# A change to a kernel

A Trainium2 kernel in Tile. Each change is traced through the code before it is run; then its result is given, and at the end why.

## The inputs

From the reference program:

~~~python
D_MODEL = 1024
BATCH = 1
SEQ = 1024
DEPTH = 1
DEC_BATCH = 8
DEC_SEQ = 8
PAST_LEN = 256
PAGE_SIZE = 128
RET_HEADS = 4
RET_DK = 128
RET_DV = 256
RET_QK = RET_HEADS * RET_DK
RET_V = RET_HEADS * RET_DV
RET_CHUNK = 128
ROPE_BASE = 10000.0
POOL_WINDOWS = (2, 4, 8, 16)
POOL_GROUPS = 4
POOL_GDIM = 128
POOL_WIDTH = POOL_GROUPS * POOL_GDIM
POOL_BUF = 15
NSA_HEADS = 8
NSA_KV_HEADS = 2
NSA_GROUP = NSA_HEADS // NSA_KV_HEADS
NSA_DH = 64
NSA_WIDTH = NSA_HEADS * NSA_DH
NSA_KV = NSA_KV_HEADS * NSA_DH
L_CMP = 32
L_SEL = 64
N_SEL = 16
WINDOW = 512
Q_BLOCK = 128
FORCE_SCORE = 1e4
N_BUCKETS = 32
MAX_DIST = 128
EPS = 1e-6
IN_SIZES = (RET_QK, RET_QK, RET_V, RET_V,
            POOL_WIDTH, POOL_WIDTH,
            NSA_WIDTH, NSA_KV, NSA_KV, NSA_KV, NSA_KV, NSA_KV, NSA_KV, 3 * NSA_HEADS, NSA_WIDTH,
            3 * D_MODEL)
D_IN = sum(IN_SIZES)
kernel_name = "hybrid_retention_pool_nsa_decoder_step"
~~~

The reference program's inputs, by name, type and shape:

~~~text
x_prompt: float32 [1, 1024, 1024]
x_sample: float32 [8, 8, 1024]
state_ret: float32 [1, 8, 4, 128, 256]
state_pool: float32 [1, 8, 15, 512]
cache_win: float32 [1, 8, 256, 2, 2, 64]
cache_cmp: float32 [1, 20, 128, 2, 2, 64]
cache_sel: float32 [1, 20, 128, 2, 2, 64]
page_table: int32 [8, 2]
norm_gain: float32 [1, 1024]
w_in: float32 [1, 1024, 8984]
w_pool: float32 [1, 4, 128, 128]
pool_scale: float32 [1, 512]
pe_cmp: float32 [1, 32, 2, 2, 64]
w_ck: float32 [1, 64, 64]
w_cv: float32 [1, 64, 64]
w_br_a: float32 [1, 1024, 1024]
w_br_b: float32 [1, 512, 1024]
w_br_c: float32 [1, 512, 1024]
w_out: float32 [1, 1024, 1024]
rel_bias: float32 [32, 8]
final_gain: float32 [1024]
~~~

## The kernel

This version passes the check below. Parts that the changes do not touch are left out, as marked.

~~~python
import math
from contextlib import ExitStack
import numpy as np
import concourse.bass as bass
import concourse.tile as tile
from concourse import mybir
F32 = mybir.dt.float32
F16 = mybir.dt.float16
BF16 = mybir.dt.bfloat16
I32 = mybir.dt.int32
AF = mybir.ActivationFunctionType
ALU = mybir.AluOpType
PSUM = bass.MemoryType.PSUM
DRAM = bass.MemoryType.DRAM
P = 128
NTOK = 1088
NT = 9
# ... lines 18 to 25 left out
IWS = 1.0 / 64.0
# ... lines 27 to 32 left out
C_NQ = 4096
# ... lines 34 to 41 left out
def shape_constants():
# ... lines 43 to 45 left out
    a4 = np.zeros((P, 4), f32)
# ... lines 47 to 87 left out
class Kern:
# ... lines 89 to 96 left out
    def nm(self, s):
        self.n += 1
        return f"{s}_{self.n}"
    def pool(self, es, name, bufs=1, space=None, side=None):
        kw = {"reuse_waits": "tile"}
        if space is not None:
            kw["space"] = space
        if side is not None:
            kw["side"] = side
        return es.enter_context(self.tc.tile_pool(name=name, bufs=bufs, **kw))
    def run(self):
# ... lines 108 to 110 left out
        with ExitStack() as es:
            self.kvstore(es)
            with ExitStack() as e1:
                self.phase_kv(e1)
            rp = self.pool(right, "gate", side="right")
# ... lines 116 to 123 left out
        with ExitStack() as eo:
            self.smc = self.pool(eo, "smc")
            with ExitStack() as es:
                self.retention(es, self.pool(es, "rps", bufs=1, space=PSUM))
# ... lines 128 to 135 stand in the diff
            self.post(self)
    def wsplit(self, hi, lo, raw):
        nc = self.nc
        nc.scalar.activation(hi, raw, AF.Copy, scale=WS)
        nc.vector.scalar_tensor_tensor(lo, raw, WS, hi, op0=ALU.mult, op1=ALU.subtract)
# ... lines 141 to 153 left out
    def load_t(self, pool, cols, tag, bufs):
        nc = self.nc
        n = sum(x[1] for x in cols)
        hi = pool.tile([P, 8, n], F16, tag=tag + "h", name=self.nm(tag + "h"), bufs=bufs)
        lo = pool.tile([P, 8, n], F16, tag=tag + "l", name=self.nm(tag + "l"), bufs=bufs)
        w = self.d["w_in"][0]
        for k in range(8):
            raw = self.wp.tile([P, 1024], F32, tag="raw", name=self.nm("raw"), bufs=3)
            o = 0
            for c0, m in cols:
                nc.sync.dma_start(raw[:, o:o + m], w[k * P:(k + 1) * P, c0:c0 + m])
                o += m
            self.wsplit(hi[:, k, :], lo[:, k, :], raw[:, :n])
        return hi, lo
    def proj_t(self, out, hi, lo, t, c0, n):
        nc = self.nc
        m = self.tm(t)
        if t == 8:
            return self.cols2(out, self.xh[:, :, 1024:NTOK], self.xl[:, :, 1024:NTOK], hi, lo, c0, n)
        for k in range(8):
            xh = self.xh[:, k, t * P:t * P + m]
            xl = self.xl[:, k, t * P:t * P + m]
            nc.tensor.matmul(out, xh, hi[:, k, c0:c0 + n], start=(k == 0), stop=False)
            nc.tensor.matmul(out, xh, lo[:, k, c0:c0 + n], start=False, stop=False)
            nc.tensor.matmul(out, xl, hi[:, k, c0:c0 + n], start=False, stop=(k == 7))
    def cols2(self, out, xh, xl, hi, lo, c0, n):
        nc = self.nc
        n2 = n // 2
        for k in range(8):
            for a, b, c in ((xh, hi, 0), (xh, lo, 1), (xl, hi, 2)):
                for s in range(2):
                    cs = slice(c0 + s * n2, c0 + s * n2 + n2)
# ... lines 186 to 195 left out
    def evac(self, out, c0, ps, n, m):
        nc = self.nc
        if m == P:
            nc.scalar.activation(out[:, c0:c0 + n], ps[:, :n], AF.Copy, scale=IWS)
            return
        for s in range(2):
            nc.scalar.activation(out[:64, c0 + s * (n // 2):c0 + (s + 1) * (n // 2)], ps[s * 64:s * 64 + 64, :n // 2],
                                 AF.Copy, scale=IWS)
    @staticmethod
    def tm(t):
        return 64 if t == 8 else P
    def setup(self, es):
        nc, d = self.nc, self.d
        self.cp = self.pool(es, "const")
        self.pp = self.pool(es, "persist")
        self.wp = self.pool(es, "wpipe")
# ... lines 212 to 222 stand in the diff
        self.xl = self.pp.tile([P, 8, NTOK], F16, name="xl")
    def norm_tile(self, xp, ps, gain, t):
        nc, d = self.nc, self.d
        m = self.tm(t)
        x = xp.tile([P, 1024], F32, tag="x", name=self.nm("x"), bufs=2)
        src = d["x_sample"].rearrange("b t c -> (b t) c") if t == 8 else d["x_prompt"][0, t * P:(t + 1) * P, :]
# ... lines 229 to 234 stand in the diff
        self.rsqrt(ss[:m, 1:2], ss[:m, 0:1], 1.0 / 1024)
        nc.vector.scalar_tensor_tensor(xs[:m], x[:m], ss[:m, 1:2], gain[:m], op0=ALU.mult, op1=ALU.mult)
        for q in range(2):
            tp = ps.tile([P, 4, P], F32, tag="tk", name=self.nm("tp"), bufs=2)
            for k in range(4):
                kk = q * 4 + k
                nc.tensor.transpose(tp[:, k, :m], xs[:m, kk * P:(kk + 1) * P], self.ident[:m, :m])
            hi = self.xh[:, q * 4:q * 4 + 4, t * P:t * P + m]
            lo = self.xl[:, q * 4:q * 4 + 4, t * P:t * P + m]
            nc.scalar.copy(hi, tp[:, :, :m])
            nc.vector.tensor_tensor(lo, tp[:, :, :m], hi, op=ALU.subtract)
    def rsqrt(self, out, ss, scale):
        nc = self.nc
        m = out.shape[0]
        nc.vector.tensor_scalar(out, ss, scale, 1e-6, op0=ALU.mult, op1=ALU.add)
        nc.gpsimd.tensor_tensor(out, out, self.half[:m], op=ALU.pow)
    def kvstore(self, es):
        self.ac = self.pool(es, "attc")
        ac = self.ac
        self.kst = ac.tile([P, 8, 1024], F16, name="kst")
        self.qst = ac.tile([P, 8, 1024], F16, name="qst")
        self.vst = ac.tile([P, 8, 2, 2, 2, 64], F16, name="vst")
# ... lines 257 to 262 left out
        self.gate = ac.tile([P, 8, 24], F32, name="gate")
# ... lines 264 to 266 left out
        self.kns = pp.tile([P, 8, 64], F16, name="kns")
        self.vns = pp.tile([P, 2, 2, 64], F16, name="vns")
        self.qsts = pp.tile([P, 8, 8, 8], F16, name="qsts")
        self.gates = pp.tile([P, 4, 3], F32, name="gates")
        self.pm = pp.tile([P, 2], F32, name="pm")
# ... lines 272 to 274 left out
    def bias_tables(self, bp, ps):
# ... lines 276 to 283 left out
            pt = ps.tile([8, 512], F32, tag="pj", name=self.nm("bt"), bufs=3)
# ... lines 285 to 291 left out
        nc.vector.tensor_copy(self.idb, self.ident)
        nc.vector.memset(self.lnb, LN_PS)
        cf = bp.tile([P, 8], F32, name="cf", bufs=1)
        nc.sync.dma_start(cf, d["rel_bias"][31:32, :].broadcast_to([P, 8]))
        nc.vector.tensor_scalar(self.cfar, cf, 8.0, None, op0=ALU.mult)
        for c in range(4):
            tr = bp.tile([P, 2, 256], F32, tag="tr", name=self.nm("tr"))
            nc.sync.dma_start(tr, self.bt_ap(Y0 - 127 + 2 * c * NY, [[1, P], [NY, 2], [1, 256]]))
            nc.gpsimd.tensor_copy(self.tnear[:, 2 * c:2 * c + 2], tr[:, :, ::-1])
        nc.vector.tensor_copy(self.tcmp[:, :, 0:22], self.cfar[:, :, None].to_broadcast([P, 8, 22]))
        nc.vector.memset(self.tcmp[:, :, 32:60], NEG)
        tcr = bp.tile([P, 8, 10], F32, name="tcr", bufs=1)
        with nc.allow_non_contiguous_dma(reason="bias of compressed keys"):
# ... lines 305 to 307 left out
    def cmp_weights(self, bp, ps):
        nc, d = self.nc, self.d
        pe = bp.tile([32, 256], F32, name="pe", bufs=1)
        nc.sync.dma_start(pe, d["pe_cmp"][0].rearrange("l a g d -> l (a g d)"))
        pt = ps.tile([P, 2], F32, tag="cm", name="pmps")
        for a in range(2):
            nc.tensor.matmul(pt[:, a:a + 1], pe[:, a * P:(a + 1) * P], self.a4[:32, 0:1], start=True, stop=True)
        nc.vector.tensor_copy(self.pm, pt)
        for g in range(2):
            for r in range(2):
                nc.sync.dma_start(self.wckd[g * 64:(g + 1) * 64, r, :], d["w_ck"][0])
            nc.sync.dma_start(self.wcvd[g * 64:(g + 1) * 64, :], d["w_cv"][0])
    def bt_ap(self, off, ap):
        b = self.btab[:, :]
        return bass.AP(tensor=b.tensor, offset=b.offset + off, ap=ap)
    def phase_kv(self, es):
        nc, d = self.nc, self.d
        wk = self.pool(es, "kvw")
        kp = self.pool(es, "kvp", bufs=2)
        bp = self.pool(es, "bp", bufs=2, side="right")
        ps = self.pool(es, "kps", bufs=1, space=PSUM)
        gain = kp.tile([P, 1024], F32, name="gain", bufs=1)
# ... lines 330 to 441 stand in the diff
        for g in range(2):
            gr = slice(g * 64, g * 64 + 64)
            kc = ps.tile([P, 32], F32, tag="kc", name=self.nm("kc"))
            nc.tensor.matmul(kc, self.wckd[gr].rearrange("p a c -> p (a c)"), cmt[gr, 0, :], start=True, stop=True)
            nc.scalar.copy(self.kcst[:, g, 0, :], kc)
            nc.vector.tensor_tensor(self.kcst[:, g, 1, :], kc, self.kcst[:, g, 0, :], op=ALU.subtract)
            vc = ps.tile([P, 64], F32, tag="kc", name=self.nm("vc"))
            nc.tensor.matmul(vc, cmr[gr].rearrange("p a c -> p (a c)"), self.wcvd[gr], start=True, stop=True)
            for r in range(4):
# ... lines 451 to 456 stand in the diff
        for i in range(8):
            for g in range(2):
                for r in range(4):
# ... lines 460 to 479 left out
    def cmp_attention(self, i, sp, ps):
        nc = self.nc
        rows = slice(i * P, i * P + P)
        s = ps.tile([P, 8, 32], F32, tag="s", name=self.nm("sc"), bufs=3)
        for h in range(8):
            for hl in range(2):
                nc.tensor.matmul(s[:, h, :], self.qst[:, h, rows], self.kcst[:, h // 4, hl, :],
# ... lines 487 to 489 left out
        nc.vector.tensor_tensor(sc, s, self.tcmp[:, :, r0:r0 + 32], op=ALU.add)
# ... lines 491 to 493 left out
        nc.vector.tensor_tensor(sc, sc, st[:, 0, :, None].to_broadcast([P, 8, 32]), op=ALU.subtract)
        nc.scalar.activation(sc, sc, AF.Exp, bias=self.lnb, scale=0.125)
# ... lines 496 to 515 left out
        nc.vector.tensor_tensor(out, tmp, gate, op=ALU.mult)
    def head_scores(self, i, g, r, sp, ps):
# ... lines 518 to 529 left out
        for br in range(2):
# ... lines 531 to 536 left out
        for br in range(2):
# ... lines 538 to 548 left out
        for c in range(nfs):
# ... lines 550 to 554 left out
            src, dst = (2, 4)[c], 0 if c == nfs - 1 else 4
            self.far(s[:, 512 * c:512 * c + n], pf[:, :n], cf, st[:, src:src + 1], st[:, dst:dst + 1])
        nm = sp.tile([P, 2], F32, tag="nm", name=self.nm("nm"), bufs=4)
# ... lines 558 to 561 left out
        s, nm = sc
# ... lines 563 to 566 left out
        for br in range(2):
# ... lines 568 to 588 left out
    def head_norm(self, i, g, o, l, oc, sp):
# ... lines 590 to 593 left out
        f = l[:, 2].rearrange("p b h -> p (b h)")[:, :, None].to_broadcast([P, 8, 64])
        nc.vector.tensor_tensor(ob.rearrange("p b h c -> p (b h) c"), o.rearrange("p b h c -> p (b h) c"), f,
                                op=ALU.mult)
        nc.gpsimd.tensor_tensor(ob[:, 0], ob[:, 0], oc[:, 4 * g:4 * g + 4, :], op=ALU.add)
        nc.gpsimd.tensor_tensor(ob[:, 0], ob[:, 0], ob[:, 1], op=ALU.add)
        return ob
    def head_out(self, i, g, ob, sp, ps):
        nc = self.nc
        tp = ps.tile([P, 2, P], F32, tag="tr", name=self.nm("to"), bufs=2)
        for jj in range(2):
            nc.tensor.transpose(tp[:, jj, :], ob[:, 0, 2 * jj:2 * jj + 2, :].rearrange("p h c -> p (h c)"), self.ident)
        self.gated(self.gc, slice(2 * g, 2 * g + 2), slice(2 * i, 2 * i + 2), tp, sp)
    def gated(self, dst, js, cs, src, pool):
        nc = self.nc
        nj, ncs = js.stop - js.start, cs.stop - cs.start
        f = dst.rearrange("p j s a c -> p j s (a c)").bitcast(F32)[:, js, cs, :]
# ... lines 610 to 613 left out
        nc.scalar.copy(dst[:, js, cs, 0, :], tv)
        nc.vector.tensor_tensor(dst[:, js, cs, 1, :], tv, dst[:, js, cs, 0, :], op=ALU.subtract)
# ... lines 616 to 619 left out
    def silu_c(self, sp, dst, c0, nj, ps):
        nc = self.nc
        for j in range(nj):
            hi, lo = self.load_c(self.d["w_in"][0][:, c0 + j * P:c0 + j * P + P])
            for s0, n in KSEG:
                pj = ps.tile([P, 512], F32, tag="pj", name=self.nm("pj"), bufs=2)
                self.proj_c(pj[:, :n], hi, lo, s0, n)
                th = sp.tile([P, 384], F32, tag="th", name=self.nm("th"), bufs=1)
                nc.scalar.activation(th[:, :n], pj[:, :n], AF.Tanh, scale=1.0 / 128)
                u = sp.tile([P, 384], F32, tag="tu", name=self.nm("tu"), bufs=1)
                nc.scalar.copy(u[:, :n], pj[:, :n])
                o = dst[:, j, s0 // 64:(s0 + n) // 64, :].rearrange("p s c -> p (s c)")
                nc.gpsimd.tensor_tensor(o, th[:, :n], u[:, :n], op=ALU.mult)
# ... lines 633 to 640 stand in the diff
        idx = sc.tile([P, 16], I32, name="idx")
        self.sidx = idx
        nc.gpsimd.iota(idx, pattern=[[0, 16]], base=0, channel_multiplier=1)
        nc.vector.scalar_tensor_tensor(idx, ptab, 128, idx, op0=ALU.mult, op1=ALU.add)
        yield
# ... lines 646 to 651 left out
        with nc.allow_non_contiguous_dma(reason="bias rows by head and token"):
            for b in range(2):
                pr = slice(b * 64, b * 64 + 64)
                nc.sync.dma_start(tr[pr, 0:256], self.bt_ap(Y0 + 1, [[NY, 8], [1, 8], [1, 256]]))
                nc.sync.dma_start(tr[pr, 256:264], self.bt_ap(Y0 - 7, [[NY, 8], [1, 8], [1, 8]]))
                for h in range(8):
                    pr2 = slice(b * 64 + h * 8, b * 64 + h * 8 + 8)
                    nc.sync.dma_start(tr[pr2, 264:272], self.bt_ap(Y0 + 1 + h * NY, [[1, 8], [32, 8]]))
                yield
        nc.vector.tensor_copy(tcs, tr[:, 0:256][:, ::-1])
        for b in range(2):
            pr = slice(b * 64, b * 64 + 64)
            for tt in range(4):
                c0 = (2 * tt + b) * 8
                nc.vector.tensor_copy(tnw[pr, tt, c0:c0 + 8], tr[pr, 256:264][:, ::-1])
                nc.vector.tensor_copy(tcc[pr, tt, c0:c0 + 8], tr[pr, 264:272][:, ::-1])
            yield
        cmts = rp.tile([P, 2, 64], F32, name="cmts", bufs=1)
        raws = {}
        for c in range(17):
# ... lines 672 to 674 left out
            if c:
                raw = raws.pop(c - 1)
                cm = ps.tile([P, 2, 4], F32, tag="sa", name=self.nm("cms"), bufs=2)
                for a in range(2):
                    nc.tensor.matmul(cm[:, a], raw[:, a * P:(a + 1) * P], self.a4, start=True, stop=True)
                for a in range(2):
                    nc.vector.tensor_scalar(cmts[:, a, 4 * c - 4:4 * c], cm[:, a], self.pm[:, a:a + 1], None,
                                            op0=ALU.add)
            yield
        self.kcs = kcs = sc.tile([P, 2, 2, 64], F16, name="kcs")
        self.vcs = vcs = sc.tile([64, 2, 2, 64], F16, name="vcs")
        for g in range(2):
            gr = slice(g * 64, g * 64 + 64)
            kc = ps.tile([P, 64], F32, tag="sa", name=self.nm("kc"), bufs=2)
            nc.tensor.matmul(kc, self.wckd[gr].rearrange("p a c -> p (a c)"), cmts[gr, 0, :], start=True, stop=True)
            nc.scalar.copy(kcs[:, g, 0, :], kc)
            nc.vector.tensor_tensor(kcs[:, g, 1, :], kc, kcs[:, g, 0, :], op=ALU.subtract)
            vc = ps.tile([64, 64], F32, tag="sa", name=self.nm("vc"), bufs=2)
            nc.tensor.matmul(vc, cmts[gr, 1, :], self.wcvd[gr], start=True, stop=True)
            nc.scalar.copy(vcs[:, g, 0, :], vc)
            nc.vector.tensor_tensor(vcs[:, g, 1, :], vc, vcs[:, g, 0, :], op=ALU.subtract)
            yield
    def gather(self, out, name, c):
# ... lines 698 to 706 stand in the diff
            raws = []
            for b in range(2):
                bb = 2 * tt + b
                raw = sp.tile([P, 2, 2, 256], F32, tag="sraw", name=self.nm("sraw"), bufs=3)
                for pg in range(2):
                    self.gather(raw[:, pg, 0, :], "cache_sel", bb * 2 + pg)
                nc.gpsimd.dma_start(raw[:, :, 1, :], d["cache_win"][0, bb].rearrange("(q p) a g c -> p q (a g c)", p=P))
# ... lines 714 to 716 left out
            for b in range(2):
                kd = sp.tile([P, 2, 2, 2, 2, 2, 64], F16, tag="skd", name=self.nm("skd"))
                for pg in range(2):
                    for br in range(2):
                        kin = raws[b][:, pg, br, 0:128].rearrange("p (g c) -> p g c", c=64)
                        kin = kin[:, :, None, :].to_broadcast([P, 2, 2, 64])
                        nc.scalar.copy(kd[:, pg, br, :, 0], kin)
                        nc.vector.tensor_tensor(kd[:, pg, br, :, 1], kin, kd[:, pg, br, :, 0], op=ALU.subtract)
                vin = raws[b][:, :, :, 128:256].rearrange("p q r (g c) -> p (q r) g c", c=64)
                vo = vs[:, b].rearrange("p q r g a c -> p (q r) g a c")
                nc.scalar.copy(vo[:, :, :, 0], vin)
                nc.vector.tensor_tensor(vo[:, :, :, 1], vin, vo[:, :, :, 0], op=ALU.subtract)
                for br in range(2):
                    tk = ps.tile([P, 8, P], F16, tag="sa", name=self.nm("stk"), bufs=2)
                    for c in range(8):
                        g, hl, pg = c // 4, (c // 2) % 2, c % 2
                        nc.tensor.transpose(tk[:, c, :], kd[:, pg, br, g, hl].rearrange("p a c -> p (a c)"),
                                            self.id16)
                    o = ks[:, b, br].rearrange("p g a k -> p (g a k)")
                    i = tk.rearrange("p a k -> p (a k)")
                    if br:
                        nc.scalar.copy(o, i)
# ... lines 739 to 742 left out
            for b in range(2):
                for g in range(2):
                    r = slice(32 * (2 * b + g), 32 * (2 * b + g) + 32)
# ... lines 746 to 759 left out
            for br in range(2):
                nc.vector.tensor_tensor_reduce(out=s[:, br * 256:br * 256 + 256], in0=s1[:, br], in1=tcs, scale=1.0,
                                               scalar=LOW, op0=ALU.add, op1=ALU.max, accum_out=st[:, br:br + 1])
                nc.vector.tensor_tensor_reduce(out=s[:, 512 + br * 64:576 + br * 64], in0=s2[:, br], in1=tnw[:, tt],
                                               scale=1.0, scalar=st[:, br:br + 1], op0=ALU.add, op1=ALU.max,
# ... lines 765 to 780 left out
            for c in range(4):
                nc.tensor.transpose(ta[:, c, :], s[:, c * P:(c + 1) * P], self.ident)
            tb = ps.tile([P, 2, P], F32, tag="st", name=self.nm("tb"), bufs=1)
            nc.tensor.transpose(tb[:, 0, :], s[:, 512:640], self.ident)
            nc.tensor.transpose(tb[:64, 1, :], s[:, 640:704], self.ident)
            ph = sp.tile([P, 6, P], F16, tag="sph", name=self.nm("sph"))
            pl = sp.tile([P, 6, P], F16, tag="spl", name=self.nm("spl"))
            for dst, src in ((slice(0, 4), ta), (slice(4, 5), tb[:, 0:1])):
                nc.scalar.copy(ph[:, dst], src)
                nc.vector.tensor_tensor(pl[:, dst], src, ph[:, dst], op=ALU.subtract)
            nc.scalar.copy(ph[:64, 5], tb[:64, 1])
            nc.vector.tensor_tensor(pl[:64, 5], tb[:64, 1], ph[:64, 5], op=ALU.subtract)
            o = ps.tile([P, 2, 64], F32, tag="sb", name=self.nm("so"), bufs=2)
            for b in range(2):
                for g in range(2):
                    r = slice(32 * (2 * b + g), 32 * (2 * b + g) + 32)
                    tp = (0, r.start)
                    rhs = [vs[:, b, c % 2, c // 2, g] for c in range(4)] + [self.vns[:, g], vcs[:, g]]
# ... lines 799 to 806 left out
            nc.vector.tensor_reduce(oc[:, 0, :], o.rearrange("p a c -> p c a"), axis=mybir.AxisListType.X, op=ALU.add)
            nc.vector.tensor_copy(oc[:, 1, :], oc[:, 0, :])
            to = ps.tile([P, 2, 8, 8], F32, tag="st", name=self.nm("sto"), bufs=1)
            nc.tensor.transpose(to.rearrange("p b h t -> p (b h t)"), oc.rearrange("p a c -> p (a c)"), self.ident)
            for b in range(2):
                c0 = (2 * tt + b) * 8
                for par in range(2):
                    pr = slice(par * 64, par * 64 + 64)
                    nc.vector.scalar_tensor_tensor(gt[pr, :, c0:c0 + 8], to[pr, b, par:8:2, :], 1.0 / 128,
                                                   self.gcf()[pr, :, 16, c0:c0 + 8], op0=ALU.mult, op1=ALU.mult)
        nc.scalar.copy(self.gc[:, :, 16, 0, :], gt)
# ... lines 818 to 825 stand in the diff
        nc.sync.dma_start(rope[:, 0:8], d["c_rope"][0:1024].rearrange("(t p) a c -> p t a c", p=P))
        nc.sync.dma_start(rope[:64, 8], d["c_rope"][1024:1088])
        mt = rc.tile([P, 4, P], F32, name="mt")
        nc.sync.dma_start(mt, d["c_mt"])
# ... lines 830 to 843 left out
        load = lambda h: self.load_t(rw, [(C_RET + h * P, P), (512 + h * P, P), (1024 + h * 256, 256)], "rw", 2)
# ... lines 845 to 848 left out
        for n in range(len(steps) + 1):
            if n < len(steps):
                h, t = steps[n]
                zs[n] = ps.tile([P, 512], F32, tag="pj", name=self.nm("z"), bufs=2)
                self.proj_t(zs[n], *w[h], t, 0, 512)
                if t == 2 and h < 3:
                    w[h + 1] = load(h + 1)
            if n:
# ... lines 857 to 863 left out
                next(prep, None)
        self.wpu = self.load_c(self.d["w_in"][0][:, C_PU:C_PU + P])
        self.ret_out(rp, ps, *late)
    def ret_tile(self, rp, ps, h, t, z, env):
# ... lines 868 to 894 left out
        qh = rp.tile([P, 2, P], F16, tag="qh", name=self.nm("qh"))
        ql = rp.tile([P, 2, P], F16, tag="ql", name=self.nm("ql"))
# ... lines 897 to 907 left out
        kh = rp.tile([P, P], F16, tag="kh", name=self.nm("kh"))
        kl = rp.tile([P, P], F16, tag="kl", name=self.nm("kl"))
        tail = rv[:m, k, 1, h:h + 1]
        nc.scalar.activation(kh[:m], rot[:m, 1], AF.Copy, scale=tail)
        nc.vector.scalar_tensor_tensor(kl[:m], rot[:m, 1], tail, kh[:m], op0=ALU.mult, op1=ALU.subtract)
        o = ps.tile([P, 256], F32, tag="sb", name=self.nm("ro"), bufs=2)
        self.mm3(o[:m], (ah[:m, :m], al[:m, :m]), (vh[:m], vl[:m]), True, t == 0)
        if t < 8:
            if t:
                self.mm3(o, (qh[:, 0, :], ql[:, 0, :]), state[1:], False, True)
            self.rstate = self.ret_state(rp, ps, h, t, state, (kh, kl), (vh, vl), float(np.exp(128 * lg[h])))
        else:
            self.ret_sample(rp, ps, h, o, qm, qh, ql, (kh, kl), (vh, vl), seq16, float(np.exp(8 * lg[h])))
# ... lines 921 to 923 left out
        nc.scalar.copy(ob[:m], o[:m])
        nc.vector.tensor_scalar(st[:m, 1:2], st[:m, 0:1], c2[:m, k, h:h + 1], 1e-6, op0=ALU.mult, op1=ALU.add)
# ... lines 926 to 928 left out
    def ret_out(self, rp, ps, h, t, ob, st):
        nc = self.nc
        m = self.tm(t)
        nc.vector.tensor_scalar(ob[:m], ob[:m], st[:m, 2:3], None, op0=ALU.mult)
        to = ps.tile([P, 2, P], F32, tag="tr", name=self.nm("rto"), bufs=2)
        for a in range(2):
            nc.tensor.transpose(to[:, a, :m], ob[:m, a * P:(a + 1) * P], self.ident[:m, :m])
        self.gated(self.ga, slice(2 * h, 2 * h + 2), slice(2 * t, 2 * t + m // 64), to[:, :, :m], rp)
# ... lines 937 to 941 left out
    def ret_state(self, rp, ps, h, t, state, k, v, gd):
        nc = self.nc
        pu = ps.tile([P, 256], F32, tag="sb", name=self.nm("ru"), bufs=2)
        self.mm3(pu, k, v, True, True)
        s = rp.tile([P, 256], F32, tag="S", name=self.nm("S"))
        if state is None:
            nc.vector.tensor_copy(s, pu)
# ... lines 949 to 955 stand in the diff
        nc.scalar.copy(sh, s)
        nc.vector.tensor_tensor(sl, s, sh, op=ALU.subtract)
        return s, sh, sl
    def ret_sample(self, rp, ps, h, o, qm, qh, ql, k, v, seq16, g8):
        nc, d = self.nc, self.d
        for a, q in ((0, qh), (1, ql)):
# ... lines 962 to 964 left out
        for a in range(2):
            nc.vector.tensor_tensor(km[:, a], k[a][:64, None, :].to_broadcast([64, 8, P]),
                                    seq16[:, :, None].to_broadcast([64, 8, P]), op=ALU.mult)
        for c in range(4):
# ... lines 969 to 972 left out
            nc.scalar.copy(sh, s0)
            nc.vector.tensor_tensor(sl, s0, sh, op=ALU.subtract)
            for b in range(2):
                bb = 2 * c + b
                r = slice(bb * 64, bb * 64 + 64)
# ... lines 978 to 983 left out
            nc.vector.scalar_tensor_tensor(sn, s0, g8, pu, op0=ALU.mult, op1=ALU.add)
            nc.gpsimd.dma_start(d["o_ret_s"][0, 2 * c:2 * c + 2, h].rearrange("b k e -> k b e"), sn)
    def pooling(self, es, ps):
        nc, d = self.nc, self.d
        bp = self.pool(es, "plc")
        wp = self.pool(es, "plw", bufs=2)
        wpl = bp.tile([P, 4, P], F32, name="wpl")
        nc.sync.dma_start(wpl, d["w_pool"][0].rearrange("g c e -> c g e"))
        psc = bp.tile([P, 4], F32, name="psc")
        with nc.allow_non_contiguous_dma(reason="512 scales by channel"):
            nc.sync.dma_start(psc, d["pool_scale"][0].rearrange("(g e) -> e g", e=P))
        nc.vector.tensor_scalar(psc, psc, 1.0 / 128, None, op0=ALU.mult)
        pcnt = bp.tile([P, 4, 16], F32, name="pcnt")
        nc.sync.dma_start(pcnt, d["c_pcnt"])
        sb = bp.tile([120, 512], F32, name="sb")
        nc.sync.dma_start(sb, d["state_pool"][0].rearrange("b s c -> (b s) c"))
        op = bp.tile([15, 512], F32, name="op")
        os_ = bp.tile([120, 512], F32, name="os")
        dds = {}
# ... lines 1003 to 1008 stand in the diff
        nc.sync.dma_start(d["o_pool_s"][0].rearrange("b s c -> (b s) c"), os_)
    def pool_sums(self, g, wp, ps, pcnt, sb, op, os_):
        nc, d = self.nc, self.d
# ... lines 1012 to 1016 left out
        for s0, n in KSEG:
            pj = ps.tile([P, 512], F32, tag="pj", name=self.nm("pj"), bufs=2)
            self.proj_c(pj[:, :n], hi, lo, s0, n)
            m = min(n, 1024 - s0)
            nc.scalar.activation(ue[:, 16 + s0:16 + s0 + m], pj[:, :m], AF.Copy, scale=IWS)
            if m < n:
                nc.scalar.activation(us[:, :, 15:23], pj[:, m:n].rearrange("p (b t) -> p b t", t=8), AF.Copy,
                                     scale=IWS)
        tb = ps.tile([P, P], F32, tag="pl", name=self.nm("ptb"), bufs=1)
        nc.tensor.transpose(tb[:, :120], sb[:, g * P:(g + 1) * P], self.ident[:120, :120])
# ... lines 1027 to 1031 left out
        nc.tensor.transpose(t1[:120], tl[:, :120], self.ident)
        nc.vector.tensor_copy(os_[:, g * P:(g + 1) * P], t1[:120])
        t2 = ps.tile([P, P], F32, tag="pl", name=self.nm("pt2"), bufs=1)
        nc.tensor.transpose(t2[:15], tl[:, 120:135], self.ident)
        nc.vector.tensor_copy(op[:, g * P:(g + 1) * P], t2[:15])
        cur, curs, sh = ue, us, 1
        while sh < w:
# ... lines 1039 to 1041 left out
            nc.vector.tensor_tensor(nx[:, a:], cur[:, a:], cur[:, a - sh:1040 - sh], op=ALU.add)
            nc.vector.tensor_tensor(nxs[:, :, a:], curs[:, :, a:], curs[:, :, a - sh:23 - sh], op=ALU.add)
# ... lines 1044 to 1052 left out
    def pool_gate(self, g, wp, ps, wpl, psc, dd):
        nc, d = self.nc, self.d
        hi, lo = self.load_c(d["w_in"][0][:, C_PG + g * P:C_PG + g * P + P])
        for s0, n in KSEG:
            pj = ps.tile([P, 512], F32, tag="pj", name=self.nm("pj"), bufs=2)
# ... lines 1058 to 1069 left out
    def output(self, es, right):
        nc, d = self.nc, self.d
        mp = self.pool(es, "mrg")
        ps = self.pool(es, "ops", bufs=1, space=PSUM)
# ... lines 1074 to 1078 left out
        with ExitStack() as e:
            wk = self.pool(e, "mwk", bufs=2)
            for j in range(8):
# ... lines 1082 to 1084 left out
                for br in range(3):
# ... lines 1086 to 1094 left out
                    for si, (s0, n) in enumerate(KSEG):
# ... lines 1096 to 1099 left out
                        pb = ps.tile([P, 512], F32, tag="pb", name=self.nm("pb"), bufs=4)
# ... lines 1101 to 1106 left out
                        dst = acc[si] if br == 0 else sg
# ... lines 1108 to 1123 left out
        nc.sync.dma_start(gain, bass.AP(tensor=fg.tensor, offset=fg.offset, ap=[[0, P], [1, 1024]]))
        xsamp = d["x_sample"].rearrange("b t c -> (b t) c")
        ysamp = d["o_y_s"].rearrange("b t c -> (b t) c")
        for t in range(NT):
            m = self.tm(t)
            rows = slice(t * P, t * P + P)
# ... lines 1130 to 1152 left out
            for q in range(2):
# ... lines 1154 to 1156 left out
                dst = ysamp[:, cq] if t == 8 else d["o_y_p"][0, rows, cq]
# ... lines 1158 to 1184 left out
~~~

## The check

Each version is built for the chip and then run in the instruction-level simulator with its race detector on. The run must end, and the outputs must be finite and agree with the reference within bounds. A version can fail by a data race, a semaphore race, a deadlock, NaN or inf, wrong values, a read of memory that it has not written, or a refusal by the build. The simulator fills memory that was never written with NaN and refuses most reads of bytes that still belong to an earlier tile. Tile gives a tile its slot at its first write; tiles of one tag take their slots in the order in which the code first writes them, while other ready work may be reordered; a deadlock over slots is found when the kernel is built. The race detector takes semaphore waits and drains, with what follows from them, as order. Queue order serves between TensorE's matmuls and transposes, except in the row-tile case below; on another engine it does not order a compute instruction's write after an earlier compute instruction's read, whatever the distance. It also counts as data races, when nothing orders them, two engines on one PSUM bank and 32-partition quadrant, reads included; two matmuls from different row tiles of one tiling mode into one bank and quadrant; and two Pool instructions in which different Q7 cores both read or both write the same 16 partitions, the cores being counted from each operand's start partition. A wait on an engine's compute instruction covers its earlier compute instructions. Most reads of SBUF or PSUM bytes last written under another tensor's name are refused, padding included.

## Change 1, to the kernel above

~~~diff
--- before.py
+++ after.py
@@ -128,8 +128,11 @@
             self.gb = self.pool(right, "gbp", side="right").tile([P, 4, 17, 2, 64], F16, name="gb")
             with ExitStack() as es:
                 ps = self.pool(es, "sps", bufs=1, space=PSUM)
-                self.sample_attention(es, ps)
-                self.pooling(es, ps)
+                sp = self.pool(es, "smp", bufs=1)
+                pool = self.pooling(es, ps)
+                next(pool)
+                self.sample_attention(sp, ps)
+                next(pool, None)
         with ExitStack() as es:
             self.output(es, right)
         if self.post:
@@ -212,11 +215,8 @@
         self.dr = self.pool(es, "scratch", space=DRAM)
         cp = self.cp
         self.ident = cp.tile([P, P], F32, name="ident")
-        nc.sync.dma_start(self.ident, d["c_ident"])
         self.id16 = cp.tile([P, P], F16, name="id16")
-        nc.vector.tensor_copy(self.id16, self.ident)
         self.a4 = cp.tile([P, 4], F32, name="a4")
-        nc.sync.dma_start(self.a4, d["c_a4"])
         self.half = cp.tile([P, 1], F32, name="half")
         nc.vector.memset(self.half, -0.5)
         self.xh = self.pp.tile([P, 8, NTOK], F16, name="xh")
@@ -229,6 +229,9 @@
         nc.sync.dma_start(x[:m], src)
         if t == 0:
             nc.sync.dma_start(gain, d["norm_gain"].broadcast_to([P, 1024]))
+            nc.sync.dma_start(self.ident, d["c_ident"])
+            nc.sync.dma_start(self.a4, d["c_a4"])
+            nc.vector.tensor_copy(self.id16, self.ident)
         xs = xp.tile([P, 1024], F32, tag="xs", name=self.nm("xs"), bufs=2)
         ss = xp.tile([P, 2], F32, tag="ss", name=self.nm("ss"), bufs=2)
         nc.scalar.activation(xs[:m], x[:m], AF.Square, accum_out=ss[:m, 0:1])
@@ -330,112 +333,20 @@
         self.norm_tile(kp, ps, gain, 0)
         kh, kl = self.load_t(wk, [(C_KV, 792)], "kv", 1)
         self.norm_tile(kp, ps, gain, 1)
-        qh, ql = self.load_t(wk, [(C_NQ, 512)], "nq", 1)
         cmt = kp.tile([P, 2, 32], F32, name="cmt", bufs=1)
-        od = d
-        for t in range(NT):
-            m = self.tm(t)
+        for t in range(NT + 1):
             if t + 2 < NT:
                 self.norm_tile(kp, ps, gain, t + 2)
-            kvz = kp.tile([P, 792], F32, tag="kvz", name=self.nm("kvz"), bufs=2)
-            pa = ps.tile([P, 512], F32, tag="pj", name=self.nm("pj"), bufs=3)
-            self.proj_t(pa, kh, kl, t, 0, 512)
-            self.evac(kvz, 0, pa, 512, m)
-            pb = ps.tile([P, 512], F32, tag="pj", name=self.nm("pj"), bufs=3)
-            self.proj_t(pb[:, :280], kh, kl, t, 512, 280)
-            self.evac(kvz, 512, pb, 280, m)
-            pq = ps.tile([P, 512], F32, tag="pj", name=self.nm("pj"), bufs=3)
-            self.proj_t(pq, qh, ql, t, 0, 512)
-            qs = kp.tile([P, 8, 2, 64], F16, tag="qs", name=self.nm("qs"))
-            if t < 8:
-                pqv = pq.rearrange("p (h c) -> p h c", c=64)
-                nc.scalar.activation(qs[:, :, 0, :], pqv, AF.Copy, scale=IWS)
-                nc.vector.scalar_tensor_tensor(qs[:, :, 1, :], pqv, IWS, qs[:, :, 0, :], op0=ALU.mult,
-                                               op1=ALU.subtract)
-            else:
-                qz = kp.tile([P, 1024], F32, tag="x", name="qz", bufs=2)[:64, :512]
-                self.evac(qz, 0, pq, 512, m)
-                qz = qz.rearrange("p (h c) -> p h c", c=64)
-                nc.scalar.copy(qs[:64, :, 0, :], qz)
-                nc.vector.tensor_tensor(qs[:64, :, 1, :], qz, qs[:64, :, 0, :], op=ALU.subtract)
             if t == 0:
                 self.cmp_weights(bp, ps)
+            if t < NT:
+                self.kv_tile(kp, bp, ps, kh, kl, cmt, t)
+            if t == 0:
+                qh, ql = self.load_t(wk, [(C_NQ, 512)], "nq", 1)
+            else:
+                self.q_tile(kp, ps, qh, ql, t - 1)
             if t == 3:
                 self.bias_tables(bp, ps)
-            rows = slice(t * P, (t + 1) * P)
-            if t < 8:
-                dst = lambda n, r: od[n][0, 0, r].rearrange("s a g c -> s (a g c)")
-                nc.gpsimd.dma_start(dst("o_cmp_p", rows), kvz[:, 0:256])
-                nc.gpsimd.dma_start(dst("o_sel_p", rows), kvz[:, 256:512])
-                if t >= 4:
-                    nc.gpsimd.dma_start(dst("o_win_p", slice(t * P - 512, t * P - 384)), kvz[:, 512:768])
-            else:
-                dst = lambda n: od[n][0].rearrange("b s a g c -> (b s) (a g c)")
-                nc.gpsimd.dma_start(dst("o_cmp_s"), kvz[:64, 0:256])
-                nc.gpsimd.dma_start(dst("o_sel_s"), kvz[:64, 256:512])
-                for b in range(8):
-                    nc.gpsimd.dma_start(od["o_win_s"][0, b, 256:264].rearrange("s a g c -> s (a g c)"),
-                                      kvz[b * 8:b * 8 + 8, 512:768])
-            kd = kp.tile([P, 2, 2, 2, 2, 64], F16, tag="kd", name=self.nm("kd"))
-            for br in range(2):
-                kin = kvz[:m, 256 + 256 * br:384 + 256 * br].rearrange("p (g c) -> p g c", c=64)
-                kin = kin[:, :, None, :].to_broadcast([m, 2, 2, 64])
-                nc.scalar.copy(kd[:m, br, :, 0], kin)
-                nc.vector.tensor_tensor(kd[:m, br, :, 1], kin, kd[:m, br, :, 0], op=ALU.subtract)
-            tk = ps.tile([P, 8, P], F16, tag="tk", name=self.nm("tk"), bufs=2)
-            for c in range(8):
-                nc.tensor.transpose(tk[:, c, :m], kd[:m, c // 4, (c // 2) % 2, c % 2].rearrange("p a c -> p (a c)"),
-                                    self.id16[:m, :m])
-            if t < 8:
-                nc.vector.tensor_copy(self.kst[:, :, rows], tk)
-            else:
-                nc.vector.tensor_copy(self.kns, tk[:, :, :64])
-            tq = ps.tile([P, 8, P], F16, tag="tk", name=self.nm("tq"), bufs=2)
-            for h in range(8):
-                nc.tensor.transpose(tq[:, h, :m], qs[:m, h].rearrange("p a c -> p (a c)"), self.id16[:m, :m])
-            if t < 8:
-                nc.scalar.copy(self.qst[:, :, rows], tq)
-            else:
-                nc.scalar.copy(self.qsts.rearrange("p b h t -> p h b t"),
-                               tq[:, :, :64].rearrange("p h (b t) -> p h b t", t=8))
-            if t < 8:
-                for br in range(2):
-                    vin = kvz[:, 384 + 256 * br:512 + 256 * br].rearrange("p (g c) -> p g c", c=64)
-                    nc.scalar.copy(self.vst[:, t, br, :, 0], vin)
-                    nc.vector.tensor_tensor(self.vst[:, t, br, :, 1], vin, self.vst[:, t, br, :, 0], op=ALU.subtract)
-            else:
-                for br in range(2):
-                    vin = kvz[:64, 384 + 256 * br:512 + 256 * br].rearrange("p (g c) -> p g c", c=64)
-                    vo = self.vns[br * 64:br * 64 + 64]
-                    vt = kp.tile([64, 2, 2, 64], F16, tag="vt", name=self.nm("vt"))
-                    nc.scalar.copy(vt[:, :, 0], vin)
-                    nc.vector.tensor_tensor(vt[:, :, 1], vin, vt[:, :, 0], op=ALU.subtract)
-                    nc.vector.tensor_copy(vo, vt)
-            ge = kp.tile([P, 24], F32, tag="ge", name=self.nm("ge"))
-            nc.scalar.activation(ge[:m], kvz[:m, 768:792], AF.Exp, scale=-1.0)
-            nc.vector.tensor_scalar(ge[:m], ge[:m], 1.0, None, op0=ALU.add)
-            if t < 8:
-                nc.vector.reciprocal(self.gate[:, t, :], ge)
-                cmps = ps.tile([P, 2, 4], F32, tag="cm", name=self.nm("cm"))
-                for a in range(2):
-                    nc.tensor.matmul(cmps[:, a, :], kvz[:, a * P:(a + 1) * P], self.a4, start=True, stop=True)
-                for a in range(2):
-                    nc.vector.tensor_scalar(cmt[:, a, 4 * t:4 * t + 4], cmps[:, a, :], self.pm[:, a:a + 1], None,
-                                            op0=ALU.add)
-            else:
-                gs = kp.tile([64, 24], F32, name="gs", bufs=1)
-                nc.vector.reciprocal(gs, ge[:64])
-                gsd = self.dr.tile([64, 24], F32, name="gsd")
-                nc.sync.dma_start(gsd, gs)
-                g0 = gsd[:, :]
-                with nc.allow_non_contiguous_dma(reason="gates by (head, token) rows"):
-                    for tt in range(4):
-                        for b in range(2):
-                            for br in range(3):
-                                nc.sync.dma_start(
-                                    self.gates[b * 64:b * 64 + 64, tt, br:br + 1],
-                                    bass.AP(tensor=g0.tensor, offset=g0.offset + (2 * tt + b) * 8 * 24 + br * 8,
-                                            ap=[[1, 8], [24, 8], [1, 1]]))
         nc.vector.memset(self.vbd, 0.0)
         cmr = kp.tile([P, 4, 32], F32, name="cmr", bufs=1)
         nc.vector.tensor_copy(cmr, cmt[:, 1:2, :].to_broadcast([P, 4, 32]))
@@ -451,6 +362,108 @@
                 rr = slice(r * 32, r * 32 + 32)
                 nc.scalar.copy(self.vbd[rr, g, 0, r, :], vc[rr])
                 nc.vector.tensor_tensor(self.vbd[rr, g, 1, r, :], vc[rr], self.vbd[rr, g, 0, r, :], op=ALU.subtract)
+    def kv_tile(self, kp, bp, ps, kh, kl, cmt, t):
+        nc, od = self.nc, self.d
+        m = self.tm(t)
+        kvz = kp.tile([P, 792], F32, tag="kvz", name=self.nm("kvz"), bufs=2)
+        pa = ps.tile([P, 512], F32, tag="pj", name=self.nm("pj"), bufs=3)
+        self.proj_t(pa, kh, kl, t, 0, 512)
+        self.evac(kvz, 0, pa, 512, m)
+        pb = ps.tile([P, 512], F32, tag="pj", name=self.nm("pj"), bufs=3)
+        self.proj_t(pb[:, :280], kh, kl, t, 512, 280)
+        self.evac(kvz, 512, pb, 280, m)
+        rows = slice(t * P, (t + 1) * P)
+        if t < 8:
+            dst = lambda n, r: od[n][0, 0, r].rearrange("s a g c -> s (a g c)")
+            nc.gpsimd.dma_start(dst("o_cmp_p", rows), kvz[:, 0:256])
+            nc.gpsimd.dma_start(dst("o_sel_p", rows), kvz[:, 256:512])
+            if t >= 4:
+                nc.gpsimd.dma_start(dst("o_win_p", slice(t * P - 512, t * P - 384)), kvz[:, 512:768])
+        else:
+            dst = lambda n: od[n][0].rearrange("b s a g c -> (b s) (a g c)")
+            nc.gpsimd.dma_start(dst("o_cmp_s"), kvz[:64, 0:256])
+            nc.gpsimd.dma_start(dst("o_sel_s"), kvz[:64, 256:512])
+            for b in range(8):
+                nc.gpsimd.dma_start(od["o_win_s"][0, b, 256:264].rearrange("s a g c -> s (a g c)"),
+                                  kvz[b * 8:b * 8 + 8, 512:768])
+        kd = kp.tile([P, 2, 2, 2, 2, 64], F16, tag="kd", name=self.nm("kd"))
+        for br in range(2):
+            kin = kvz[:m, 256 + 256 * br:384 + 256 * br].rearrange("p (g c) -> p g c", c=64)
+            kin = kin[:, :, None, :].to_broadcast([m, 2, 2, 64])
+            nc.scalar.copy(kd[:m, br, :, 0], kin)
+            nc.vector.tensor_tensor(kd[:m, br, :, 1], kin, kd[:m, br, :, 0], op=ALU.subtract)
+        tk = ps.tile([P, 8, P], F16, tag="tk", name=self.nm("tk"), bufs=2)
+        for c in range(8):
+            nc.tensor.transpose(tk[:, c, :m], kd[:m, c // 4, (c // 2) % 2, c % 2].rearrange("p a c -> p (a c)"),
+                                self.id16[:m, :m])
+        if t < 8:
+            nc.vector.tensor_copy(self.kst[:, :, rows], tk)
+        else:
+            nc.vector.tensor_copy(self.kns, tk[:, :, :64])
+        if t < 8:
+            for br in range(2):
+                vin = kvz[:, 384 + 256 * br:512 + 256 * br].rearrange("p (g c) -> p g c", c=64)
+                nc.scalar.copy(self.vst[:, t, br, :, 0], vin)
+                nc.vector.tensor_tensor(self.vst[:, t, br, :, 1], vin, self.vst[:, t, br, :, 0], op=ALU.subtract)
+        else:
+            for br in range(2):
+                vin = kvz[:64, 384 + 256 * br:512 + 256 * br].rearrange("p (g c) -> p g c", c=64)
+                vo = self.vns[br * 64:br * 64 + 64]
+                vt = kp.tile([64, 2, 2, 64], F16, tag="vt", name=self.nm("vt"))
+                nc.scalar.copy(vt[:, :, 0], vin)
+                nc.vector.tensor_tensor(vt[:, :, 1], vin, vt[:, :, 0], op=ALU.subtract)
+                nc.vector.tensor_copy(vo, vt)
+        ge = kp.tile([P, 24], F32, tag="ge", name=self.nm("ge"))
+        nc.scalar.activation(ge[:m], kvz[:m, 768:792], AF.Exp, scale=-1.0)
+        nc.vector.tensor_scalar(ge[:m], ge[:m], 1.0, None, op0=ALU.add)
+        if t < 8:
+            nc.vector.reciprocal(self.gate[:, t, :], ge)
+            cmps = ps.tile([P, 2, 4], F32, tag="cm", name=self.nm("cm"))
+            for a in range(2):
+                nc.tensor.matmul(cmps[:, a, :], kvz[:, a * P:(a + 1) * P], self.a4, start=True, stop=True)
+            for a in range(2):
+                nc.vector.tensor_scalar(cmt[:, a, 4 * t:4 * t + 4], cmps[:, a, :], self.pm[:, a:a + 1], None,
+                                        op0=ALU.add)
+        else:
+            gs = kp.tile([64, 24], F32, name="gs", bufs=1)
+            nc.vector.reciprocal(gs, ge[:64])
+            gsd = self.dr.tile([64, 24], F32, name="gsd")
+            nc.sync.dma_start(gsd, gs)
+            g0 = gsd[:, :]
+            with nc.allow_non_contiguous_dma(reason="gates by (head, token) rows"):
+                for tt in range(4):
+                    for b in range(2):
+                        for br in range(3):
+                            nc.sync.dma_start(
+                                self.gates[b * 64:b * 64 + 64, tt, br:br + 1],
+                                bass.AP(tensor=g0.tensor, offset=g0.offset + (2 * tt + b) * 8 * 24 + br * 8,
+                                        ap=[[1, 8], [24, 8], [1, 1]]))
+    def q_tile(self, kp, ps, qh, ql, t):
+        nc = self.nc
+        m = self.tm(t)
+        rows = slice(t * P, (t + 1) * P)
+        pq = ps.tile([P, 512], F32, tag="pj", name=self.nm("pj"), bufs=3)
+        self.proj_t(pq, qh, ql, t, 0, 512)
+        qs = kp.tile([P, 8, 2, 64], F16, tag="qs", name=self.nm("qs"))
+        if t < 8:
+            pqv = pq.rearrange("p (h c) -> p h c", c=64)
+            nc.scalar.activation(qs[:, :, 0, :], pqv, AF.Copy, scale=IWS)
+            nc.vector.scalar_tensor_tensor(qs[:, :, 1, :], pqv, IWS, qs[:, :, 0, :], op0=ALU.mult,
+                                           op1=ALU.subtract)
+        else:
+            qz = kp.tile([P, 1024], F32, tag="x", name="qz", bufs=2)[:64, :512]
+            self.evac(qz, 0, pq, 512, m)
+            qz = qz.rearrange("p (h c) -> p h c", c=64)
+            nc.scalar.copy(qs[:64, :, 0, :], qz)
+            nc.vector.tensor_tensor(qs[:64, :, 1, :], qz, qs[:64, :, 0, :], op=ALU.subtract)
+        tq = ps.tile([P, 8, P], F16, tag="tk", name=self.nm("tq"), bufs=2)
+        for h in range(8):
+            nc.tensor.transpose(tq[:, h, :m], qs[:m, h].rearrange("p a c -> p (a c)"), self.id16[:m, :m])
+        if t < 8:
+            nc.scalar.copy(self.qst[:, :, rows], tq)
+        else:
+            nc.scalar.copy(self.qsts.rearrange("p b h t -> p h b t"),
+                           tq[:, :, :64].rearrange("p h (b t) -> p h b t", t=8))
     def prompt_attention(self, sp, ps):
         nc = self.nc
         prev = out = None
@@ -633,8 +646,6 @@
                 nc.gpsimd.tensor_tensor(o, o, u[:, :n], op=ALU.add)
     def sample_prep(self, rp, ps):
         nc, d, sc = self.nc, self.d, self.smc
-        nc.gpsimd.dma_start(d["o_win_s"][0, :, 0:256].rearrange("b s a g c -> b s (a g c)"),
-                            d["cache_win"][0].rearrange("b s a g c -> b s (a g c)"))
         ptab = rp.tile([P, 16], I32, name="ptab", bufs=1)
         pt = d["page_table"]
         nc.sync.dma_start(ptab, bass.AP(tensor=pt.tensor, offset=pt.offset, ap=[[0, P], [1, 16]]))
@@ -698,9 +709,10 @@
         rows = self.d[name][0].rearrange("n p a g c -> (n p) (a g c)")
         self.nc.gpsimd.indirect_dma_start(out=out, out_offset=None, in_=rows,
                                           in_offset=bass.IndirectOffsetOnAxis(ap=self.sidx[:, c:c + 1], axis=0))
-    def sample_attention(self, es, ps):
+    def sample_attention(self, sp, ps):
         nc, d = self.nc, self.d
-        sp = self.pool(es, "smp", bufs=1)
+        nc.sync.dma_start(d["o_win_s"][0, :, 0:256].rearrange("b s a g c -> b s (a g c)"),
+                          d["cache_win"][0].rearrange("b s a g c -> b s (a g c)"))
         tcs, tnw, tcc, kcs, vcs = self.tcs, self.tnw, self.tcc, self.kcs, self.vcs
         gt = sp.tile([P, 4, 64], F32, name="sgt")
         for tt in range(4):
@@ -818,8 +830,8 @@
         nc.vector.tensor_tensor(self.gc[:, :, 16, 1, :], gt, self.gc[:, :, 16, 0, :], op=ALU.subtract)
     def retention(self, es, ps):
         nc, d = self.nc, self.d
+        rw = self.pool(es, "rw")
         rc = self.pool(es, "rc")
-        rw = self.pool(es, "rw")
         rp = self.pool(es, "rp", bufs=2)
         lg = np.log1p(-np.exp2(-5.0 - np.arange(4)))
         rope = rc.tile([P, 9, 2, P], F32, name="rope")
@@ -949,7 +961,7 @@
         else:
             nc.vector.scalar_tensor_tensor(s, state[0], gd, pu, op0=ALU.mult, op1=ALU.add)
         if t == 7:
-            nc.gpsimd.dma_start(self.d["o_ret_p"][0, 0, h], s)
+            nc.sync.dma_start(self.d["o_ret_p"][0, 0, h], s)
             return None
         sh = rp.tile([P, 256], F16, tag="Sh", name=self.nm("Sh"))
         sl = rp.tile([P, 256], F16, tag="Sl", name=self.nm("Sl"))
@@ -1003,6 +1015,8 @@
         for q in range(5):
             if q < 4:
                 dds[q] = self.pool_sums(q, wp, ps, pcnt, sb, op, os_)
+            if q == 0:
+                yield
             if q:
                 self.pool_gate(q - 1, wp, ps, wpl, psc, dds.pop(q - 1))
         nc.sync.dma_start(d["o_pool_p"][0, 0], op)
~~~

### Trace

1. Hunks in order.
   - run: `smp` is opened before `pooling`. `pooling` becomes a generator, run up to its yield, then `sample_attention(sp, ps)`, then `next(pool, None)`.
   - setup / norm_tile: loads of `ident` and `a4`, and the `id16` copy, move into `norm_tile` at `t == 0`.
   - phase_kv: the body splits into `kv_tile` and `q_tile`, with Q one trip late. The `nq` weights load after `kv_tile(0)`. Tags include `pj`, `tk`, `cm`, `x`, `qs`, `kvz`.
   - sample_prep / sample_attention: the DRAM-to-DRAM copy into `o_win_s` rows 0:256 moves from gpsimd to sync, and later.
   - retention: `rw` opens before `rc`. ret_state: the `o_ret_p` store goes to sync.
   - pooling: a `yield` at `q == 0`.

2. Constants. Does anything read `ident`, `id16` or `a4` before they are written? `setup` now only creates those tiles, and its own remaining instructions touch `half`. `phase_kv` starts with `self.norm_tile(kp, ps, gain, 0)`. Within that call the order is the x load, gain, `dma_start(self.ident, ...)`, `dma_start(self.a4, ...)`, `tensor_copy(self.id16, self.ident)`, then Square, and only later `nc.tensor.transpose(..., self.ident[:m, :m])`. The `a4` reader is `cmp_weights` at t=0, and the `id16` readers are the `tk` and `tq` transposes; both follow. Parts of `kvstore` that run earlier are left out; the printed ones only create tiles. Every printed reader comes after its writer under the same tile, and Tile puts in the semaphores.

3. Loop bounds of phase_kv, by hand.
   - t=0: norm 2, `cmp_weights` (writes `pm`), `kv_tile(0)` (reads `pm` for `cmt[:, :, 0:4]`), then `load_t` gives `qh, ql`.
   - t=1: norm 3, `kv_tile(1)`, `q_tile(0)`.
   - t=3: norm 5, `kv_tile(3)`, `q_tile(2)`, `bias_tables`.
   - t=6: norm 8, the last, as 6 + 2 = 8 < 9.
   - t=8: `kv_tile(8)`, `q_tile(7)`.
   - t=9: `if t < NT` is false, and `q_tile(8)` runs.

   Each of tiles 0..8 gets one K/V pass and one Q pass. `q_tile(t)` reads `self.xh` columns of token tile t, written by a norm two or more trips earlier. `qh` is bound before its first use, since the `else` begins at t=1.

4. Scope of the split methods. Does any name go missing? `kv_tile` uses `od = self.d`, `m`, `rows`, `kvz`, `cmt`, `kh`, `kl`, all bound. `q_tile` uses `m`, `rows`, `pq`, `qs`, `tq`, all bound. `phase_kv` keeps `nc, d`. After the loop, `cmr` reads `cmt[:, 1:2, :]`, whose 32 columns are filled 4 per tile for t=0..7. Nothing is undefined or partly filled.

5. Slots in phase_kv. Can a slot cycle form? `pj` has 3 slots, with first writes pa(t), pb(t), pq(t-1). Each is evacuated by ScalarE or VectorE in the same block, and no tile waits for a later one. `tk` has 2 slots: two `tp` per norm, then `tk`, then `tq`. Each is read right after its transposes. `x` has 2 slots; `qz` takes one at t=9, after norm 8's x has been consumed by its scalar_tensor_tensor. `kvz` is finished inside `kv_tile`. The `raw` tiles of `nq` wait only for earlier `wsplit`s. `qs` lives within `q_tile`. No cycle remains.

6. Contents for the 64-row tile. `q_tile(8)`: `evac(qz, 0, pq, 512, 64)` writes `qz[:64]` columns 0:256 and 256:512 from the two partition halves of `pq`. Then `qs[:64]` is written, `tq[:, h, :64]` transposed, and `tq[:, :, :64]` copied to `qsts`. Reads match writes.

7. Generator order. `next(pool)` opens `plc` and `plw`, loads constants, and runs `pool_sums(0)`. At the yield, `dds[0]` is live. `next(pool, None)` resumes at `if q:` with q=0, which is skipped, then q=1..4 run `pool_sums(1..3)` and `pool_gate(0..3)`, then the `o_pool_p` and `o_pool_s` stores; the end is swallowed by the default. Nothing of pooling is dropped. `dds[0]` had to outlive `pool_sums(1)` in any case, and `sample_attention` draws its SBUF work tiles from `smp`, not `plw`. `wpu` is loaded at the end of `retention`, before either.

8. Space. Were `smp`, `plc` and `plw` open together earlier? The removed lines passed the same `es` to both methods, so all three lay in one stack in the order smp, plc, plw; the order is unchanged. The PSUM pool `sps` holds the tags of both callers either way, so the sum is the same. Printed `sa`, `sb` and `st` belong to the sample part, `pj` and `pl` to pooling, so interleaving crosses no printed slot.

9. The moved copy. Both sides are DRAM, which the sync queue can copy without cast or accumulate. Writers of `o_win_s`: `kv_tile(8)` writes rows 256:264, the copy rows 0:256, which are disjoint. `cache_win` is only read, here and by the gpsimd loads. Could the HWDGE limit of the Trainium skill's DMA page, 65,535 descriptors per engine, matter? The slowest dim is 8, so k=8. Each engine moves one batch of 256 rows of 1 KiB: at most 256 descriptors by row, far below the limit.

10. Remaining hunks. `o_ret_p` from `s`: both are plain fp32 by the printed tile, and SBUF to DRAM on sync is legal. Tile holds the `S` slot until the DMA lands. `rw` before `rc` shifts addresses only; slots reused from closed pools carry Tile's waits, and the total is equal.

11. Weighing. The riskiest new access is the `ident` read in the first transpose, now inside the function that loads it; it is closed by the load standing ahead of it in the same call. The delayed Q pass and the single-yield generator also close. The left-out lines leave a small remainder. The forecast is a pass.

Verdict before the run: it passes the check (chance of passing: 88 in 100).

### Result

The version passed the check.

## Why change 1 passed

A near version read memory that it had not written, or went out of bounds:

~~~text
RuntimeError: Attempt to read data for sbuf tensor pm_92 (id: 28) accessed memory that's uninitialized
~~~

From that version to this one:

~~~diff
--- before.py
+++ after.py
@@ -338,9 +338,10 @@
             if t + 2 < NT:
                 self.norm_tile(kp, ps, gain, t + 2)
+            if t == 0:
+                self.cmp_weights(bp, ps)
             if t < NT:
                 self.kv_tile(kp, bp, ps, kh, kl, cmt, t)
             if t == 0:
                 qh, ql = self.load_t(wk, [(C_NQ, 512)], "nq", 1)
-                self.cmp_weights(bp, ps)
             else:
                 self.q_tile(kp, ps, qh, ql, t - 1)
~~~

The easiest place to break was the order of `self.cmp_weights(bp, ps)` and `self.kv_tile(kp, bp, ps, kh, kl, cmt, t)` on the first trip. `cmp_weights` writes `self.pm` with `nc.vector.tensor_copy(self.pm, pt)`. `kv_tile` reads it, for `t < 8`, as the per-partition scalar `self.pm[:, a:a + 1]` when it fills `cmt[:, a, 4 * t:4 * t + 4]`. Before the change, `cmp_weights` stood at `t == 0` in the middle of the body, ahead of that read. Once the body is a method, a call kept in `phase_kv` must precede the whole method; the lines `if t == 0: self.cmp_weights(bp, ps)` ahead of `if t < NT:` do this.

The near version differs only there: it called `cmp_weights` after `kv_tile`, beside the `nq` load. Its message names `pm_92` as uninitialized, which fits the read in `kv_tile(0)`.

The deciding rule comes from the check as stated and from the message: most reads of memory not yet written are refused, this one of `self.pm` among them. Tile orders a read after the writes that the code has already issued; a write issued later cannot serve it.

The moved constants hold likewise: `ident`, `a4` and `id16` are written in `norm_tile` at `t == 0`, ahead of the transposes in that call.

The trace in hindsight. Step 3 decided it: on trip 0 it puts `cmp_weights` (writes `pm`) before `kv_tile(0)` (reads `pm`), the very order that the near version breaks. It notes this in passing, and step 11 gives the riskiest access as `ident` instead.

Step 2 is false in "The `a4` reader is `cmp_weights` at t=0": `kv_tile` also reads `self.a4` in the `cmps` matmul for t=0..7, as does `sample_prep`. All come after the load, so the conclusion stands.

Step 5 is incomplete in "with first writes pa(t), pb(t), pq(t-1)": `bias_tables`, called at t=3 with the same `ps`, also takes `pj` for its `pt`. The lines that read that tile are left out; the pass shows that no slot deadlock came of it.

Counts that hold: nine K/V and nine Q passes over ten trips, `cmt` 8 × 4 = 32 columns, and 256 rows of 1 KiB per batch in the moved copy.

Steps 2, 7 and 8 rest partly on left-out lines: the rest of `kvstore`, the pool bodies, the sample tiles. The pass settles those for the simulator; on a chip, not run.

To carry over. When a loop body is split into methods, list each small tile set up on the first trip and check that its writer comes in the code before the first read of it, inside a method or ahead of it, not merely on the same trip.
